# A change to a kernel

A Trainium2 kernel in Tile. Each change is traced through the code before it is run; then its result is given, and at the end why.

## The inputs

From the reference program:

~~~python
D_MODEL = 2048
BATCH = 1
SEQ = 512
DEPTH = 1
CHUNK = 64
Q_BLOCK = 128
EPS = 1e-6
CONV_WIDTH = 1024
CONV_K = 3
MLA_HEADS = 16
Q_LORA = 512
KV_LORA = 512
QK_NOPE = 128
QK_ROPE = 64
V_HEAD = 128
MLA_WIDTH = MLA_HEADS * V_HEAD
ROPE_THETA = 10000.0
MEM_TOKENS = 256
MEM_HEADS = 4
MEM_HEAD_DIM = 256
MEM_WIDTH = MEM_HEADS * MEM_HEAD_DIM
IN_SPLITS = (
    CONV_WIDTH, CONV_WIDTH, CONV_WIDTH, CONV_WIDTH,
    Q_LORA, KV_LORA, QK_ROPE, MLA_WIDTH,
    MEM_WIDTH, MEM_WIDTH,
    D_MODEL, D_MODEL, D_MODEL,
)
IN_WIDTH = sum(IN_SPLITS)
kernel_name = "hybrid_conv_mla_memory_block"
_drawn_inputs = setup_inputs
def setup_inputs(seed: int = 0) -> dict:
    key = jax.random.key(seed)
    ks = jax.random.split(key, 24)
    f32 = jnp.float32
    def w(k, shape, fan_in):
        return jax.random.normal(k, shape, f32) * (fan_in ** -0.5)
    def gain(k, shape):
        return 1.0 + 0.02 * jax.random.normal(k, shape, f32)
    x = jax.random.normal(ks[0], (BATCH, SEQ, D_MODEL), f32)
    offsets = jax.random.randint(ks[1], (BATCH, 1), 0, 64, dtype=jnp.int32) * CHUNK
    positions = (offsets + jnp.arange(SEQ, dtype=jnp.int32)[None, :]).astype(jnp.int32)
    mem = jax.random.normal(ks[2], (BATCH, MEM_TOKENS, D_MODEL), f32)
    L = DEPTH
    return {
        "x": x,
        "positions": positions,
        "mem": mem,
        "norm_g": gain(ks[3], (L, D_MODEL)),
        "w_in": w(ks[4], (L, D_MODEL, IN_WIDTH), D_MODEL),
        "conv_w": w(ks[5], (L, CONV_K, CONV_WIDTH), CONV_K),
        "w_conv_out": w(ks[6], (L, CONV_WIDTH, D_MODEL), CONV_WIDTH),
        "mla_q_norm_g": gain(ks[7], (L, Q_LORA)),
        "w_uq": w(ks[8], (L, Q_LORA, MLA_HEADS * (QK_NOPE + QK_ROPE)), Q_LORA),
        "mla_kv_norm_g": gain(ks[9], (L, KV_LORA)),
        "w_ukv": w(ks[10], (L, KV_LORA, MLA_HEADS * (QK_NOPE + V_HEAD)), KV_LORA),
        "mla_qn_nope_g": gain(ks[11], (L, QK_NOPE)),
        "mla_qn_rope_g": gain(ks[12], (L, QK_ROPE)),
        "mla_kn_nope_g": gain(ks[13], (L, QK_NOPE)),
        "mla_kn_rope_g": gain(ks[14], (L, QK_ROPE)),
        "w_mla_out": w(ks[15], (L, MLA_WIDTH, D_MODEL), MLA_WIDTH),
        "mem_norm_g": gain(ks[16], (L, D_MODEL)),
        "w_mem_kv": w(ks[17], (L, D_MODEL, 2 * MEM_WIDTH), D_MODEL),
        "mem_qn_g": gain(ks[18], (L, MEM_HEAD_DIM)),
        "mem_kn_g": gain(ks[19], (L, MEM_HEAD_DIM)),
        "w_mem_out": w(ks[20], (L, MEM_WIDTH, D_MODEL), MEM_WIDTH),
        "w_o": w(ks[21], (L, D_MODEL, D_MODEL), D_MODEL),
    }
def setup_inputs(seed=0):
    import zlib
    import numpy as np
    out = dict(_drawn_inputs(seed))
    spreads = {}
    factors = {'norm_g': 4.709,
     'mla_q_norm_g': 42.467,
     'mla_kv_norm_g': 50.678,
     'mla_qn_nope_g': 48.624,
     'mla_qn_rope_g': 64.0,
     'mla_kn_nope_g': 49.142,
     'mla_kn_rope_g': 64.0,
     'mem_norm_g': 43.198,
     'mem_qn_g': 44.11,
     'mem_kn_g': 46.175}
    for name, (base, spread) in spreads.items():
        noise = np.random.default_rng([zlib.crc32(name.encode()), seed]).standard_normal(out[name].shape)
        drawn = base * np.exp(spread * noise) if base else spread * noise
        out[name] = __import__('jax').numpy.asarray(drawn.astype(out[name].dtype))
    for name, factor in factors.items():
        out[name] = (out[name] * factor).astype(out[name].dtype)
    return out
~~~

## The kernel

This version passes the check below. Parts that the changes do not touch are left out, as marked.

~~~python
from collections import defaultdict
from contextlib import ExitStack
import numpy as np
import concourse.bacc as bacc
import concourse.bass as bass
import concourse.tile as tile
from concourse import mybir
from concourse.bass_utils import run_bass_kernel_spmd
F32 = mybir.dt.float32
F32R = mybir.dt.float32r
I32 = mybir.dt.int32
AF = mybir.ActivationFunctionType
ALU = mybir.AluOpType
AX = mybir.AxisListType
P = 128
S = 512
D = 2048
KB = D // P
NTB = S // P
HS = S // 2
# ... lines 21 to 28 left out
KC = 2
ORDER_FIRST = "ppppp0p0p0p1p1p0p1"
ORDER = "pp0Lppp01pp01pp01p"
ORDER_LAST = "0p0p1pLp0p1p0p1p1"
# ... lines 33 to 39 stand in the diff
def parts_of(value, bits, n):
    out = []
    for _ in range(n):
# ... lines 43 to 51 left out
def r32(ap):
    return ap.bitcast(F32)
# ... lines 54 to 56 left out
    def tile(self, shape, dtype, name, tag=None, **kw):
        n = 4 * int(np.prod(shape[1:]))
        if n < LINE:
            return self.small.tile(shape, dtype, name=name, tag=tag or f"{self.name}_{name}",
                                   bufs=4 if tag else 1)
        if n % LINE:
            assert len(shape) == 2
            full = [shape[0], -(-n // LINE) * LINE // 4]
            return self.pool.tile(full, dtype, name=name, tag=tag or name, **kw)[:, :shape[1]]
        return self.pool.tile(shape, dtype, name=name, tag=tag or name, **kw)
def body(ctx, tc, a, out):
    nc = tc.nc
    act, vec, pool = nc.scalar, nc.vector, nc.gpsimd
    small = ctx.enter_context(tc.tile_pool(name="small", bufs=1))
    def open_pool(name, side="left", bufs=1):
        es = ExitStack()
        p = es.enter_context(tc.tile_pool(name=name, bufs=bufs, side=side, reuse_waits="tile"))
        return Lines(p, small, name), es.close
    const = Lines(ctx.enter_context(tc.tile_pool(name="const", bufs=1)), small, "const")
    wpool = Lines(ctx.enter_context(tc.tile_pool(name="wts", bufs=2)), small, "wts")
    small.tile([P, SMALL_FILL], F32, name="fill")
# ... lines 78 to 87 stand in the diff
            vec.tensor_tensor(out=lo, in0=src, in1=r32(hi), op=ALU.subtract)
        else:
            vec.scalar_tensor_tensor(out=lo, in0=src, scalar=g, in1=r32(hi),
                                     op0=ALU.mult, op1=ALU.subtract)
    def load_w(src, n, cut=False):
        raw = wpool.tile([P, KC, 512], F32, tag="raw", name="raw", bufs=4)
        raw = raw.rearrange("p k n -> p (k n)")[:, :KC * n]
# ... lines 95 to 98 left out
    def weights(raw, n, cut=False):
        hi = wpool.tile([P, KC, 512], F32R, tag="whi", name="whi")
        lo = wpool.tile([P, KC, 512], F32R, tag="wlo", name="wlo")
        hi = hi.rearrange("p k n -> p (k n)")[:, :KC * n]
        lo = lo.rearrange("p k n -> p (k n)")[:, :KC * n]
# ... lines 104 to 109 left out
    def mm3(o, s, m, start, stop, shared=False):
        nc.tensor.matmul(o, lhsT=s[0], rhs=m[0], start=start, stop=False, skip_group_check=shared)
        nc.tensor.matmul(o, lhsT=s[0], rhs=m[1], start=False, stop=False, skip_group_check=shared)
        nc.tensor.matmul(o, lhsT=s[1], rhs=m[0], start=False, stop=stop, skip_group_check=shared)
    def dense(src, n, xT, mode, tag, nblk=4):
        banks = [bank(tag) for _ in range(nblk)]
        for _ in dense_steps(banks, src, n, xT, mode):
            pass
        return banks
    def dense_steps(banks, src, n, xT, mode, before=None, nk=None, fine=False, cut=False, ahead=()):
        raws = {}
        nblk, nch = len(banks), (nk or len(xT)) // KC
# ... lines 122 to 146 left out
        vec.tensor_scalar(out=t, in0=ss, scalar1=scale, scalar2=eps, op0=ALU.mult, op1=ALU.add)
        pool.tensor_tensor(out=r, in0=t, in1=mhalf[:, :n], op=ALU.pow)
        return r
    def transpose4(src, tag="aux"):
# ... lines 151 to 156 left out
    ident = const.tile([P, P], F32, name="ident")
# ... lines 158 to 163 left out
    pht, close_ht = open_pool("ht", "left")
# ... lines 165 to 200 left out
        vec.tensor_scalar(out=v, in0=b[:, :2], scalar1=1.0 / D, scalar2=EPS, op0=ALU.mult, op1=ALU.add)
        pool.tensor_tensor(out=mr, in0=v, in1=mhalf[:, :2], op=ALU.pow)
        vec.tensor_scalar(out=me, in0=v, scalar1=EPS, scalar2=None, op0=ALU.mult)
# ... lines 204 to 221 left out
        rows = pst.tile([P, NTB, P], F32, name="xrows")
# ... lines 223 to 228 left out
            xs = pst.tile([P, S], F32, tag="xs", name="xs", bufs=2)
# ... lines 230 to 237 left out
    for grp in range(4):
        banks = [bank("acc") for _ in range(2)]
        for c, _ in enumerate(dense_steps(banks, a["w_mem_kv"][grp], 512, mT, "T", nk=KB, cut=grp == 0,
                                          before=memory_chunk if grp == 0 else None)):
# ... lines 242 to 282 left out
    for _ in making:
# ... lines 284 to 304 left out
        vec.tensor_scalar(out=ang[:, i, :], in0=invf, scalar1=pos_f[:, i:i + 1], scalar2=None, op0=ALU.mult)
    T0 = 2.0 * np.pi
    T1 = 4096.0 * T0
# ... lines 308 to 313 left out
        vec.tensor_scalar(out=o, in0=i, scalar1=inv, scalar2=MAGIC, op0=ALU.mult, op1=ALU.add)
        vec.tensor_scalar(out=o, in0=o, scalar1=-MAGIC, scalar2=None, op0=ALU.add)
    def less(o, i, n, c):
        vec.scalar_tensor_tensor(out=o, in0=n, scalar=-c, in1=i, op0=ALU.mult, op1=ALU.add)
# ... lines 318 to 330 left out
    vec.tensor_scalar(out=ang, in0=ang, scalar1=3.1415925, scalar2=-3.1415925, op0=ALU.min, op1=ALU.max)
# ... lines 332 to 335 left out
    vec.tensor_tensor(out=cs, in0=cs, in1=cs, op=ALU.mult)
    vec.tensor_scalar(out=cs, in0=cs, scalar1=-2.0, scalar2=1.0, op0=ALU.mult, op1=ALU.add)
    for n, (nm, p) in enumerate((("q", pc), ("k", pcr))):
# ... lines 339 to 361 left out
    def latent(banks, src, n, mode="T"):
        for _ in dense_steps(banks, src, n, hT, mode):
# ... lines 364 to 372 left out
    banks = [bank("acc") for _ in range(NTB)]
    for _ in latent(banks, a["w_ckv0"], 288):
# ... lines 375 to 387 left out
    banks = [bank("aux") for _ in range(NTB)]
    for _ in latent(banks, a["w_ckv1"], 288):
# ... lines 390 to 396 left out
        vec.tensor_tensor(out=s2[:, 0:1], in0=css[i][:, 0:1], in1=css[i][:, 1:2], op=ALU.add)
        vec.tensor_scalar(out=s2[:, 0:1], in0=s2[:, 0:1], scalar1=1.0 / 8.0, scalar2=None, op0=ALU.mult)
# ... lines 399 to 401 left out
        vec.tensor_scalar(out=e, in0=s2[:, 0:1], scalar1=1.0 / 64, scalar2=EPS, op0=ALU.mult, op1=ALU.add)
        vec.tensor_scalar(out=e, in0=e, scalar1=EPS, scalar2=None, op0=ALU.mult)
        kscale.append((r[:, 0:1], e))
        vec.tensor_scalar(out=krn[:, i, :], in0=b[:, 224:288], scalar1=r[:, 1:2], scalar2=None, op0=ALU.mult)
# ... lines 406 to 425 left out
        acc = None
# ... lines 427 to 437 left out
        vec.tensor_scalar(out=qe, in0=b[:, :NTB], scalar1=1.0 / 512, scalar2=EPS, op0=ALU.mult, op1=ALU.add)
        vec.tensor_scalar(out=qe, in0=qe, scalar1=EPS, scalar2=None, op0=ALU.mult)
# ... lines 440 to 447 left out
        banks = [bank(vbank) for _ in range(NTB)]
# ... lines 449 to 470 left out
        banks = [bank("acc") for _ in range(NTB)]
# ... lines 472 to 488 left out
        vec.tensor_tensor(out=qd, in0=qa, in1=qb, op=ALU.add)
    res0 = []
    first = project(0, res0, "aux")
# ... lines 492 to 505 left out
        pair = parts(pa, f"pt3{i}", 256)
# ... lines 507 to 527 left out
        ps = []
# ... lines 529 to 566 left out
        for j, (q0, hi, lo) in enumerate(pts):
# ... lines 568 to 586 left out
    late = None
# ... lines 588 to 590 left out
    for grp in range(NG):
# ... lines 592 to 610 left out
    pht, close_ht = open_pool("ht2", "right")
    for k in (15, 14, 11, 10, 9, 8, 13, 12):
        late_blocks[k] = pht.tile([P, 2, S], F32R, name=f"hU{k}")
    for _ in pj:
        pass
    class Chunk:
        def __init__(self, us, prep, mm, lead=2, pre=None):
# ... lines 618 to 621 left out
    plan, at, phases = [], defaultdict(list), defaultdict(list)
    todo, spare, force, patient = [], [], set(), set()
    now, seq = [-3], [0]
    def later(delay, us, fn):
        seq[0] += 1
        todo.append((now[0] + delay, seq[0], us, fn))
    room_of = {"y": 4, "r0": 1, "r1": 1, "m": 8}
    used = defaultdict(int)
    def when(c, tag, fn):
        def hook():
            if used[tag] >= room_of[tag]:
                when(now[0] + 1, tag, fn)
            else:
# ... lines 635 to 640 stand in the diff
        raws_free.remove(k)
        if k == "W":
            return k, wpool.tile([P, KC, 512], dtype, tag="raw", name=name, bufs=4)
        return k, psw.tile([P, KC, 512], dtype, tag="raw", name=name, bufs=6)
    def when_raw(c, n, kind, fn):
        def hook():
            if len(raws_free if kind is None else [k for k in raws_free if k == kind]) < n:
                when_raw(now[0] + 1, n, kind, fn)
            else:
                fn()
        at[c].append(hook)
    def freed(tag, n=1):
        used[tag] -= n
        assert used[tag] >= 0, tag
# ... lines 655 to 696 left out
    def piece(fn, *tiles, by=None):
        def run_():
            fn()
        run_.ready = lambda: all(t() is not None for t in tiles)
        if by is not None:
            run_.by = by
        return run_
    psw = pres = ppq = None
    npart = [0]
    def parts_tile():
        p = wpool
        if psw is not None:
            p = wpool if npart[0] % 3 < 2 else psw
            npart[0] += 1
# ... lines 711 to 724 stand in the diff
            hold = {}
            def load(hold=hold, c=c):
                t = take_raw("W")[1].rearrange("p k n -> p (k n)")
                nc.sync.dma_start(t, src[c])
                hold["raw"] = t
            def prep(hold=hold):
                hi, lo = parts_tile()
                split(hold["raw"], hi, lo)
                raws_free.append("W")
# ... lines 734 to 745 stand in the diff
        return first, banks
    PRODUCTS = (("P1", "X", "00"), ("P7", "Y", "T3"), ("P5", "Z", "T1"), ("P6", "W", "T2"),
                ("P2", "X", "10"), ("P4", "Y", "T4"), ("P3", "Z", "11"))
    def pair(t):
        return t.rearrange("p (b t) -> p b t", b=2)
    PLAIN_ORDER = [(n, ch) for n in range(7) for ch in range(2)]
    HALVES_ORDER = [(n, ch) for ch in range(2) for n in range(4)] + PLAIN_ORDER[8:]
    def block_group(src, tokens, consume, loads=(-8, -7, -3, -2), add=None, halves=False):
        first = len(plan)
        w, kinds, bk, sc = {}, {}, {}, {}
        loaded = [0, 2, 4, 1, 3, 5, 6, 7] if halves else list(range(8))
        def load():
            for _ in range(2):
                i = loaded.pop(0)
                kinds[i], t = take_raw()
                w[i] = t.rearrange("p k n -> p (k n)")
                nc.sync.dma_start(w[i], src[i])
# ... lines 763 to 775 left out
                sc["r1"] = pres.tile([P, 2, S], F32, tag="r1", name="r1")
                vec.tensor_tensor(out=sc["r1"][:, :, HS:], in0=pair(sc["u"]), in1=pair(sc["v"]), op=ALU.add)
            def c00():
                used["r0"] += 1
                sc["r0"] = pres.tile([P, 2, S], F32, tag="r0", name="r0")
# ... lines 781 to 784 left out
                        vec.tensor_tensor(out=sc["r0"][:, nb, :HS], in0=bk["X"][:, nb * HS:(nb + 1) * HS],
                                          in1=add[nb][:, :HS], op=ALU.add)
            def c10():
                vec.tensor_tensor(out=sc["r1"][:, :, :HS], in0=pair(bk["Y"]), in1=pair(sc["u"]), op=ALU.add)
            def c01():
                vec.tensor_tensor(out=sc["r0"][:, :, HS:], in0=pair(bk["Z"]), in1=pair(sc["u"]), op=ALU.add)
# ... lines 791 to 797 left out
                    vec.tensor_tensor(out=sc["r1"][:, nb], in0=sc["r1"][:, nb], in1=add[2 + nb], op=ALU.add)
# ... lines 799 to 804 left out
                "P5": [(0, 0.69, lambda: vec.tensor_tensor(out=sc["v"], in0=bk["Z"], in1=sc["v"], op=ALU.add))],
                "P6": [(0, 0.69, lambda: vec.tensor_tensor(out=sc["u"], in0=bk["W"], in1=sc["u"], op=ALU.add)),
                       (0, 0.69, c11)],
# ... lines 808 to 810 left out
        for n, ch in HALVES_ORDER if halves else PLAIN_ORDER:
                name, bn, xn = PRODUCTS[n]
                hold = {}
                def pre(name=name, ch=ch, hold=hold):
# ... lines 815 to 818 left out
                    else:
                        hold["s"] = o = w01 if name == "P5" else w00
                        i0, i1, op = {"P5": lambda: (w01, w[4 + ch], ALU.add), "P6": lambda: (w01, w00, ALU.subtract),
# ... lines 822 to 824 left out
                def prep(name=name, ch=ch, hold=hold):
                    src_ = hold["s"] if "s" in hold else w[{"P1": 0, "P4": 4, "P2": 6}[name] + ch]
                    hi, lo = parts_tile()
                    split(src_, hi, lo)
                    done_raw(*{"P5": (2 + ch,), "P4": (4 + ch,), "P3": (ch,)}.get(name, ()))
                    hold["w"] = tuple(t.rearrange("p (k n) -> p k n", k=4) for t in (hi, lo))
# ... lines 831 to 840 stand in the diff
                        cols = slice(nb * P, (nb + 1) * P)
                        for kp in range(4):
                            mm3(o, (hi[:, kp, cols], lo[:, kp, cols]), tokens[4 * ch + kp][xn],
                                opens and nb == 0 and kp == 0, ch == 1 and kp == 3, True)
                k = Chunk(2.88, prep, mm, 2, pre if name in ("P7", "P5", "P6", "P3") else None)
# ... lines 846 to 852 stand in the diff
            kinds[i], t = take_raw()
            w[i] = t.rearrange("p k n -> p (k n)")
            nc.sync.dma_start(w[i], src[i])
        order = [(name, ch) for ch in range(4) for name in ("P1", "P7", "P5", "P6")]
        order += [("P4", ch) for ch in range(4)]
        order += [(name, ch) for ch in range(4) for name in ("P2", "P3")]
        for ch in range(4):
            for b in range(3):
                when_raw(max(-3, first + max(4 * ch + b // 2 - early, -3 if early < 6 else -9)), 1, None,
                         lambda i=4 * b + ch: load(i))
            when_raw(first + 20 + 2 * ch - 6, 1, None, lambda i=12 + ch: load(i))
        def after(name):
            def u():
                used["r0"] += 1
                sc["u"] = pres.tile([P, 2, S], F32, tag="r0", name="u2")
                for tb in range(2):
                    act.activation(sc["u"][:, tb], bk["X"][tb], AF.Copy)
# ... lines 870 to 874 left out
            def add(o, i0, i1):
                return [(0, 0.69, piece(lambda tb=tb: vec.tensor_tensor(out=o(tb), in0=i0(tb), in1=i1(tb), op=ALU.add),
                                        by=len(plan) + 9 if i0 is su else end + 1)) for tb in range(2)]
            end = first + max(i for i, (n, _) in enumerate(order) if n == name)
# ... lines 879 to 881 left out
                    "P5": lambda: add(sv, ps("Z"), sv),
                    "P6": lambda: add(su, ps("W"), su) + add(sv, su, sv) + results("11", sv, None, None),
# ... lines 884 to 886 left out
        for name, ch in order:
            bn, xn = {n: (b, x) for n, b, x in PRODUCTS}[name]
            hold = {}
            def pre(name=name, ch=ch, hold=hold):
                w00, w01 = w[ch], w[4 + ch]
                if name == "P7":
                    hold["s"] = psw.tile([P, KC, 512], F32, tag="s3", name="s3", bufs=2).rearrange("p k n -> p (k n)")
                    vec.tensor_tensor(out=hold["s"], in0=w00, in1=w01, op=ALU.subtract)
                else:
                    hold["s"] = o = w01 if name == "P5" else w00
                    i0, i1, op = {"P5": lambda: (w01, w[8 + ch], ALU.add), "P6": lambda: (w01, w00, ALU.subtract),
                                  "P3": lambda: (w[12 + ch], w00, ALU.subtract)}[name]()
                    vec.tensor_tensor(out=o, in0=i0, in1=i1, op=op)
            def prep(name=name, ch=ch, hold=hold):
                src_ = hold["s"] if "s" in hold else w[{"P1": 0, "P4": 8, "P2": 12}[name] + ch]
                hi, lo = parts_tile()
                split(src_, hi, lo)
                raws_free.extend(kinds[i] for i in {"P5": (4 + ch,), "P4": (8 + ch,), "P3": (ch, 12 + ch)}.get(name, ()))
# ... lines 905 to 912 stand in the diff
                    for k in range(KC):
                        x = tokens[KC * ch + k][xn]
                        mm3(bk[bn][tb], (x[0][:, cols], x[1][:, cols]), tuple(t[:, k] for t in hold["w"]),
                            opens and k == 0, ch == 3 and k == KC - 1, True)
            k = Chunk(2.72, prep, mm, 2, pre if name in ("P7", "P5", "P6", "P3") else None)
            if ch == 3:
# ... lines 919 to 927 stand in the diff
    def sums_of(e, o, t1, then=lambda: None):
        t = pres.tile([P, S], F32, tag="u", name="t32")
        t4 = pres.tile([P, HS], F32, tag="v", name="t4", bufs=1)
# ... lines 931 to 936 left out
    def split_sums(t, t4, f):
        split(pair(t), f[:, 0, :2], f[:, 1, :2])
        split(t4, f[:, 0, 2], f[:, 1, 2])
    def build(p, tokens, eo, tag):
        hd = {}
        def sums():
            e, o = hd["eo"] = eo()
            t = hd["t"] = pres.tile([P, S], F32, tag="u", name="t32")
            vec.tensor_tensor(out=t[:, :HS], in0=o[:, HS:], in1=e[:, HS:], op=ALU.subtract)
            vec.tensor_tensor(out=e[:, HS:], in0=e[:, HS:], in1=e[:, :HS], op=ALU.subtract)
            vec.tensor_tensor(out=t[:, HS:], in0=t[:, :HS], in1=e[:, :HS], op=ALU.add)
# ... lines 948 to 965 stand in the diff
    mydram = dram.tile([8, P, S], F32, name="mydram")
    def y_tile(src):
        t = pres.tile([P, S], F32, tag="y", name="y", bufs=4)
        nc.sync.dma_start(t, src)
        return t
    ppq, close_q = open_pool("memq", "left")
    heads = {}
    def query_parts(grp, banks):
        def one(i):
            h, f = divmod(i, 2)
            hd = heads.setdefault(2 * grp + h, {"q": []})
# ... lines 977 to 1074 left out
        def gate(i):
            vec.tensor_tensor(out=ys[i], in0=banks[i], in1=ys[i], op=ALU.mult)
            later(1, 0, lambda: stored(i))
# ... lines 1078 to 1114 left out
        def sums():
            f = f_tile(p)
            tx[p] = operands(xt[p], xt[p + 8], f)
            if p % 4 == 0:
                t1s["tile"] = take_raw("p")[1]
            t1 = t1s["tile"].rearrange("p k n -> p (k n)")[:, (p % 4) * HS:(p % 4 + 1) * HS]
            t1s[p] = t1
            hold["t"] = sums_of(hold["eo"][:, 0], hold["eo"][:, 1], t1)
            hold["f"] = f
            if 2 <= p < 6:
                raws_free.append("p")
            else:
                freed(f"r{p % 2}")
# ... lines 1128 to 1148 left out
        def consume(half, r):
            wc = G_CONV + 3 * cb
            if half:
                def silu():
                    keep["bz"] = r()
                    act.activation(r()[:, 1], r()[:, 1], AF.Silu)
                return [(1, 0, silu)]
            def cu():
                used["y"] += 1
                keep["cu"] = pres.tile([P, S], F32, tag="y", name="cu", bufs=4)
                vec.tensor_tensor(out=keep["cu"], in0=r()[:, 0], in1=r()[:, 1], op=ALU.mult)
            def tap(n):
                cv, u = r()[:, 0, 2 - n:], keep["cu"][:, :S - 2 + n]
                if n == 2:
                    act.activation(cv, u, AF.Copy, scale=g(wc + 2))
                else:
                    vec.scalar_tensor_tensor(out=cv, in0=u, scalar=g(wc + n), in1=cv, op0=ALU.mult, op1=ALU.add)
                if n == 0:
                    freed("y")
            def times(nb):
                vec.tensor_tensor(out=r()[:, 0], in0=r()[:, 0], in1=keep["bz"][:, nb], op=ALU.mult)
            return [(0, 0.69, cu), (1, 0, lambda: tap(2)), (1, 0.75, lambda: tap(1)), (1, 0.75, lambda: tap(0)),
                    (2, 0.69, lambda: times(0)), (2, 0.69, lambda: times(1)),
                    (4, 0, lambda: nc.scalar.dma_start(adram[8 + cb], r()[:, 0]))]
# ... lines 1173 to 1175 left out
        def load(i):
            ys[i] = y_tile(ydram[4 * grp + i])
        for i in (2, 3, 0, 1):
            when(first + 6, "y", lambda i=i: load(i))
        def gate(r, nb, i):
            vec.tensor_tensor(out=r[:, nb], in0=r[:, nb], in1=ys[i], op=ALU.mult)
            freed("y")
        def consume(half, r):
            out_ = []
            for nb in range(2):
                i = 2 * half + nb
                out_ += [(1, 0, lambda nb=nb: act.activation(r()[:, nb], r()[:, nb], AF.Silu)),
                         (1, 0.69, lambda nb=nb, i=i: gate(r(), nb, i)),
                         (3, 0, lambda nb=nb, i=i: nc.scalar.dma_start(adram[16 + 4 * grp + i], r()[:, nb]))]
            return out_
        return consume
    def gate_group(j0):
        def consume(half, r):
            out_ = []
            for nb in range(2):
                out_ += [(1, 0, lambda nb=nb: act.activation(r()[:, nb], r()[:, nb], AF.Sigmoid)),
# ... lines 1197 to 1202 stand in the diff
            block_group(a["w_conv"][cb], tx, conv_group(cb), AFTER_PLAIN, halves=True)
        else:
# ... lines 1205 to 1214 stand in the diff
            t = take_raw("W", "araw")[1]
            for k in range(KC):
                nc.sync.dma_start(t[:, k], adram[n0 + KC * c + k])
            raws[c] = t
# ... lines 1219 to 1227 left out
        for c in range(4):
            when_raw(first + (-4, -2, 0, 1)[c], 1, "W", lambda c=c: load(c))
            for k in range(KC):
# ... lines 1231 to 1237 stand in the diff
                when(c, "y", lambda i=i: sgs.append(y_tile(gdram[gate + j + i])))
            plan[-1].done = [(d if gates is None else d - (g0 + nch - first), us, fn) for i in range(n // P)
                             for d, us, fn in result(j + i, lambda i=i: banks[i],
# ... lines 1241 to 1252 left out
    def mem_result(j, b, sg):
        def store():
            nc.scalar.dma_start(mdram[j], sg())
# ... lines 1256 to 1262 stand in the diff
            eo = pres.tile([P, 2, S], F32, tag=f"r{p % 2}", name="eo")
            for i in range(2):
                nc.sync.dma_start(eo[:, i], adram[16 + p + 8 * i])
# ... lines 1266 to 1331 stand in the diff
            n, t = int(name[0]), int(name[1])
            xs[name, tb] = y_tile(a["xrow"][2 * t + tb][:, 1024 * grp + 512 * n:1024 * grp + 512 * (n + 1)])
        for c, name in ((9, "11"), (13, "10"), (18, "00"), (20, "01")):
            for tb in range(2):
                when(first + c, "y", lambda name=name, tb=tb: load(name, tb))
        def results(name, o, i0, i1):
            n, t = int(name[0]), int(name[1])
            y = lambda tb: xs.get((name, tb))
            inx = o is not None
            def add(a0, a1, tb):
                vec.tensor_tensor(out=o(tb) if inx else y(tb), in0=a0(tb), in1=a1(tb), op=ALU.add)
            def store(tb, eng):
                eng.dma_start(out[2 * t + tb][:, 1024 * grp + 512 * n:1024 * grp + 512 * (n + 1)],
                              o(tb) if inx else y(tb))
                if not inx:
                    freed("y")
            out_ = []
            for tb in range(2):
# ... lines 1350 to 1357 left out
                else:
                    out_ += [(0, 0.69, piece(lambda tb=tb: add(i0, y, tb), x,
                                             by=first + (27 if name == "00" else 20)))]
# ... lines 1361 to 1368 left out
            end = grp == 1 and name in ("00", "01")
            for tb in range(2):
                out_ += [(0 if end else 2, 0, lambda tb=tb: store(tb, nc.sync if end and tb else nc.scalar))]
# ... lines 1372 to 1383 stand in the diff
    close_r()
    close_sw()
    close_f()
# ... lines 1387 to 1396 left out
def two_by_two(w, cols, near=False):
    w = np.concatenate([w[:, c0:c0 + n] for c0, n in cols], axis=1)
    if near:
        w = w.reshape(8, 2, P, 512).transpose(1, 0, 2, 3)
# ... lines 1401 to 1409 stand in the diff
def layout(inp):
    i = {k: np.asarray(v) for k, v in inp.items()}
    w_in = i["w_in"][0]
# ... lines 1413 to 1431 left out
    a["w_ckv0"] = chunks(w_in, [(4608, 288)])
    a["w_ckv1"] = chunks(w_in, [(4608 + 288, 288)])
    a["w_uq"] = groups(i["w_uq"][0], 0, 3072, 384)
# ... lines 1435 to 1441 stand in the diff
    a["w_conv_out"] = groups(i["w_conv_out"][0], 0, 1536)
# ... lines 1443 to 1451 stand in the diff
    arrays = layout(inputs)
    nc = bacc.Bacc("TRN2", target_bir_lowering=False, num_devices=1)
    aps = {k: nc.dram_tensor(f"in_{k}", v.shape, mybir.dt.from_np(v.dtype), kind="ExternalInput").ap()
# ... lines 1455 to 1460 left out
~~~

## The check

Each version is built for the chip and then run in the instruction-level simulator with its race detector on. The run must end, and the outputs must be finite and agree with the reference within bounds. A version can fail by a data race, a semaphore race, a deadlock, NaN or inf, wrong values, a read of memory that it has not written, or a refusal by the build. The simulator fills memory that was never written with NaN and refuses most reads of bytes that still belong to an earlier tile. Tile gives a tile its slot at its first write; tiles of one tag take their slots in the order in which the code first writes them, while other ready work may be reordered; a deadlock over slots is found when the kernel is built.

## Change 1, to the kernel above

~~~diff
--- before.py
+++ after.py
@@ -33,7 +33,7 @@
 LOAD_X = (6, 7, 8, 9, 10, 11, 12, 13)
 MAKE_H = 17
 LINE = 512
-SMALL_FILL = 48
+SMALL_FILL = 16
 TOP_FILL = 120
 G_NORM, G_MEM, G_Q, G_KV, G_QN, G_KN, G_MQ, G_MK, G_CONV, G_END = (
     0, 16, 32, 36, 40, 41, 42, 44, 46, 70)
@@ -78,10 +78,14 @@
     top = ctx.enter_context(tc.tile_pool(name="top", bufs=1, side="right"))
     top.tile([P, TOP_FILL], F32, name="topfill")
     dram = ctx.enter_context(tc.tile_pool(name="dram", bufs=1, space=bass.MemoryType.DRAM))
-    psum = ctx.enter_context(tc.tile_pool(name="ps", bufs=4, space=bass.MemoryType.PSUM))
+    psum = ctx.enter_context(tc.tile_pool(name="ps", bufs=2, space=bass.MemoryType.PSUM))
     ctx.enter_context(tc.manual_schedule(engines={mybir.EngineType.SP}))
+    turns = defaultdict(int)
+    def bank_of(tag):
+        return psum.tile([P, 512], F32, tag=tag, name=tag)
     def bank(tag):
-        return psum.tile([P, 512], F32, tag=tag, name=tag)
+        turns[tag] += 1
+        return bank_of(f"{tag}{turns[tag] % 2}")
     def split(src, hi, lo, g=None):
         act.activation(hi, src, AF.Copy, scale=1.0 if g is None else g)
         if g is None:
@@ -635,6 +639,14 @@
                 used[tag] += 1
                 fn()
         at[c].append(hook)
+    def in_turn(tag, loads):
+        def hook():
+            while loads and loads[0][0] <= now[0] and used[tag] < room_of[tag]:
+                used[tag] += 1
+                loads.pop(0)[1]()
+            if loads:
+                at[max(loads[0][0], now[0] + 1)].append(hook)
+        at[loads[0][0]].append(hook)
     raws_free = ["W"] * 4
     def take_raw(kind=None, name="raw", dtype=F32):
         k = raws_free[0] if kind is None else kind
@@ -711,14 +723,16 @@
         hi, lo = (p.tile([P, KC, 512], F32R, tag=t, name=t, bufs=2 if p is wpool else 1).rearrange(
             "p k n -> p (k n)") for t in ("whi", "wlo"))
         return hi, lo
-    tags = [0]
+    pairs = ["aux0", "aux1", "acc0", "acc1"]
+    def take_pairs(n):
+        t = pairs[:n]
+        pairs[:] = pairs[n:] + t
+        return t
     def next_banks(n=4, tag=None):
         if tag is not None:
-            tags[0] = ("aux", "acc").index(tag)
-        else:
-            tags[0] += 1
-        return [bank("acc" if tags[0] % 2 else "aux") for _ in range(n)]
-    def plain_group(src, nch, kc, n, xs, early=4, lead=2, tag=None):
+            return [bank(tag) for _ in range(n)]
+        return [bank_of(t) for t in take_pairs(n // 2) for _ in range(2)]
+    def plain_group(src, nch, kc, n, xs, early=4, lead=2, tag=None, mode="F"):
         banks = []
         first = len(plan)
         for c in range(nch):
@@ -734,12 +748,14 @@
                 hold["w"] = tuple(t.rearrange("p (k n) -> p k n", k=kc) for t in (hi, lo))
             def mm(hold=hold, c=c):
                 if c == 0:
-                    banks.extend(next_banks(n // P, tag))
+                    banks.extend(next_banks(n // P if mode == "F" else NTB, tag))
                 hi, lo = hold["w"]
-                for i in range(n // P):
+                for i in range(len(banks)):
                     for k in range(kc):
                         cols = slice(i * P, (i + 1) * P)
-                        mm3(banks[i], (hi[:, k, cols], lo[:, k, cols]), xs(c * kc + k),
+                        x, w = xs(c * kc + k), (hi[:, k], lo[:, k])
+                        s, m = (w, x) if mode == "F" else (x, w)
+                        mm3(banks[i], (s[0][:, cols], s[1][:, cols]), m,
                             c == 0 and k == 0, c == nch - 1 and k == kc - 1)
             k = Chunk(5.44, prep, mm, lead)
             when_raw(max(-3, k.index - early), 1, "W", load)
@@ -831,10 +847,9 @@
                 def mm(ch=ch, bn=bn, xn=xn, hold=hold):
                     opens = bn not in bk
                     if not bk:
-                        tags[0] += 1
-                        bk["tag"] = "acc" if tags[0] % 2 else "aux"
+                        bk["pairs"] = take_pairs(2)
                     if opens:
-                        bk[bn] = bank(bk["tag"])
+                        bk[bn] = bank_of(bk["pairs"]["XYZW".index(bn) // 2])
                     hi, lo = hold["w"]
                     for nb in range(2):
                         o = bk[bn][:, nb * HS:(nb + 1) * HS]
@@ -846,7 +861,7 @@
                 if ch:
                     k.done = results(name)
         return first
-    def block_group_t(src, tokens, results, tags_, early=6):
+    def block_group_t(src, tokens, results, early=6):
         first = len(plan)
         w, kinds, bk, sc = {}, {}, {}, {}
         def load(i):
@@ -905,8 +920,11 @@
                 hold["w"] = tuple(t.rearrange("p (k n) -> p k n", k=KC) for t in (hi, lo))
             def mm(name=name, ch=ch, bn=bn, xn=xn, hold=hold):
                 opens = bn not in bk
+                if not bk:
+                    bk["pairs"] = take_pairs(4)
+                    pairs[:] = [bk["pairs"][i] for i in (3, 1, 0, 2)]
                 if opens:
-                    bk[bn] = [bank(tags_["XYZW".index(bn)]) for _ in range(2)]
+                    bk[bn] = [bank_of(bk["pairs"]["XYZW".index(bn)]) for _ in range(2)]
                 last = name in ("P2", "P3", "P4", "P6")
                 for tb in range(2):
                     cols = slice(tb * P, (tb + 1) * P)
@@ -919,9 +937,11 @@
                 k.done = after(name)
         return first
     def operands(b0, b1, f):
-        return {"00": (b0[:, 0, :HS], b0[:, 1, :HS]), "T1": (b0[:, 0, HS:], b0[:, 1, HS:]),
-                "10": (b1[:, 0, :HS], b1[:, 1, :HS]), "11": (b1[:, 0, HS:], b1[:, 1, HS:]),
-                "T3": (f[:, 0, 0], f[:, 1, 0]), "T2": (f[:, 0, 1], f[:, 1, 1]), "T4": (f[:, 0, 2], f[:, 1, 2])}
+        d = {"00": (b0[:, 0, :HS], b0[:, 1, :HS]), "T1": (b0[:, 0, HS:], b0[:, 1, HS:]),
+             "T3": (f[:, 0, 0], f[:, 1, 0]), "T2": (f[:, 0, 1], f[:, 1, 1]), "T4": (f[:, 0, 2], f[:, 1, 2])}
+        if b1 is not None:
+            d.update({"10": (b1[:, 0, :HS], b1[:, 1, :HS]), "11": (b1[:, 0, HS:], b1[:, 1, HS:])})
+        return d
     pf = None
     def f_tile(p):
         return pf.tile([P, 2, 3, HS], F32R, name=f"f{p}")
@@ -948,18 +968,18 @@
         def evens():
             hd["f"] = f_tile(p)
             hd["b0"] = block()[0]
-            hd["b1"] = pht.tile([P, 2, S], F32R, name=f"hU{p + 8}")
-            tokens[p] = operands(hd["b0"], hd["b1"], hd["f"])
+            tokens[p] = operands(hd["b0"], None, hd["f"])
             split(hd["eo"][0], hd["b0"][:, 0], hd["b0"][:, 1])
         def forms():
-            t4 = hd["t4"] = pres.tile([P, HS], F32, tag="v", name="t4", bufs=1)
+            t4 = pres.tile([P, HS], F32, tag="v", name="t4", bufs=1)
             vec.tensor_tensor(out=t4, in0=hd["eo"][1][:, :HS], in1=hd["t"][:, HS:], op=ALU.subtract)
-            split(pair(hd["t"]), hd["f"][:, 0, :2], hd["f"][:, 1, :2])
+            split_sums(hd["t"], t4, hd["f"])
         def odds():
-            split(hd["t4"], hd["f"][:, 0, 2], hd["f"][:, 1, 2])
-            split(hd["eo"][1], hd["b1"][:, 0], hd["b1"][:, 1])
+            b1 = pht.tile([P, 2, S], F32R, name=f"hU{p + 8}")
+            tokens[p] = operands(hd["b0"], b1, hd["f"])
+            split(hd["eo"][1], b1[:, 0], b1[:, 1])
             freed(tag)
-        return [(1.26, sums), (0.69, evens), (1.11, forms), (1.11, odds)]
+        return [(1.26, sums), (0.69, evens), (1.53, forms), (0.69, odds)]
     adram = dram.tile([32, P, S], F32, name="adram")
     gdram = dram.tile([48, P, S], F32, name="gdram")
     mdram = dram.tile([KB, P, S], F32, name="mdram")
@@ -1197,6 +1217,36 @@
                          (2, 0, lambda nb=nb: nc.scalar.dma_start(gdram[j0 + 2 * half + nb], r()[:, nb]))]
             return out_
         return consume
+    def rows(j, name, tb):
+        return 4 * (2 * j + int(name[0])) + 2 * int(name[1]) + tb
+    def gate_rows(n0, grp):
+        first = len(plan)
+        def results(name, o, i0, i1):
+            ts = {}
+            def made(tb):
+                if o is not None:
+                    vec.tensor_tensor(out=o(tb), in0=i0(tb), in1=i1(tb), op=ALU.add) if i0 is not None else None
+                    ts[tb] = o(tb)
+                    return
+                used["y"] += 1
+                ts[tb] = pres.tile([P, S], F32, tag="y", name="gy", bufs=4)
+                if i1 is None:
+                    act.activation(ts[tb], i0(tb), AF.Sigmoid)
+                else:
+                    vec.tensor_tensor(out=ts[tb], in0=i0(tb), in1=i1(tb), op=ALU.add)
+            def sigmoid(tb):
+                act.activation(ts[tb], ts[tb], AF.Sigmoid)
+            def store(tb):
+                nc.scalar.dma_start(gdram[n0 + rows(grp, name, tb)], ts[tb])
+                if o is None:
+                    freed("y")
+                elif tb:
+                    freed({"11": "r1", "01": "r0"}[name])
+            out_ = [(0, 0 if i1 is None else 0.69, piece(lambda tb=tb: made(tb), by=first + 29)) for tb in range(2)]
+            if not (o is None and i1 is None):
+                out_ += [(1, 0, lambda tb=tb: sigmoid(tb)) for tb in range(2)]
+            return out_ + [(2, 0, lambda tb=tb: store(tb)) for tb in range(2)]
+        return results
     AFTER_PLAIN = (-3, -2, -1, 0)
     for cb in range(8):
         if cb == 0:
@@ -1205,10 +1255,12 @@
             block_group(a["w_conv"][cb], tx, conv_group(cb))
     for grp in range(4):
         block_group(a["w_mlaz"][grp], tx, mlaz_group(grp, len(plan)))
-    for n, nm in enumerate(("w_gmem", "w_gconv", "w_gmla")):
-        for grp in range(4):
-            block_group(a[nm][grp], tx, gate_group(16 * n + 4 * grp))
-    def projection(weights_, n0, gate, result, halves=None, gates=None):
+    for grp in range(4):
+        block_group(a["w_gconv"][grp], tx, gate_group(16 + 4 * grp))
+    for n, nm in ((0, "w_gmem"), (2, "w_gmla")):
+        for grp in range(2):
+            block_group_t(a[nm][grp], tx, gate_rows(16 * n, grp))
+    def projection(weights_, n0, gate, result, halves=None, gates=None, mode="F"):
         first = len(plan)
         acts, raws = [], {}
         def load(c):
@@ -1231,7 +1283,7 @@
                 at[first + (-2, -1, 1, 2)[c]].append(
                     lambda n=KC * c + k: later(0, 0.69, piece(lambda: parts_(n), lambda: raws.get(n // KC))))
         def group(src, nch, kc, n, j):
-            g0, banks = plain_group(src, nch, kc, n, lambda k: acts[k], early=3)
+            g0, banks = plain_group(src, nch, kc, n, lambda k: acts[k], early=3, mode=mode)
             sgs = []
             for i in range(n // P):
                 c = g0 + nch - 2 if gates is None else first + gates[(j + i) // 2]
@@ -1256,7 +1308,7 @@
             freed("y")
         return [(0, 0.69, piece(lambda: vec.tensor_tensor(out=sg(), in0=b(), in1=sg(), op=ALU.mult), sg)),
                 (1, 0, store)]
-    first = projection(a["w_mem_out"], 0, 0, mem_result)
+    first = projection(a["w_mem_out"], 0, 0, mem_result, mode="T")
     ta = [None] * 8
     for p in range(8):
         def load(p=p):
@@ -1266,66 +1318,102 @@
             spare.extend(build(p, ta, lambda: (eo[:, 0], eo[:, 1]), f"r{p % 2}"))
         when(first + 3 + 3 * p // 2, f"r{p % 2}", load)
     at[len(plan)].append(flush_spare)
-    def mla_group(grp, first):
+    def mla_rows(grp):
+        first = len(plan)
         ys = {}
-        def load(half, nb, k):
-            j = 4 * grp + 2 * half + nb
-            ys[half, nb, k] = y_tile(mdram[j] if k else gdram[32 + j])
-        for half in (1, 0):
-            for nb in range(2):
-                for k in range(2):
-                    when(first + (16, 8)[half], "y", lambda half=half, nb=nb, k=k: load(half, nb, k))
-        def merge(r, half, nb, k):
-            vec.tensor_tensor(out=r[:, nb], in0=r[:, nb], in1=ys[half, nb, k], op=(ALU.mult, ALU.add)[k])
-            freed("y")
-        def consume(half, r):
+        def load(name, tb, k):
+            ys[name, tb, k] = y_tile((mdram if k else gdram[32:])[rows(grp, name, tb)])
+        in_turn("y", [(first + c, lambda name=name, tb=tb, k=k: load(name, tb, k))
+                      for c, name in ((12, "11"), (16, "10"), (20, "00"), (24, "01"))
+                      for k in range(2) for tb in range(2)])
+        def results(name, o, i0, i1):
+            y = lambda tb, k: (lambda: ys.get((name, tb, k)))
+            end = first + {"11": 20, "10": 28, "00": 29, "01": 30}[name]
+            inx = o is not None
             out_ = []
-            for nb in range(2):
-                for k in range(2):
-                    out_.append((1 if half else 3, 0.69, piece(lambda nb=nb, k=k: merge(r(), half, nb, k),
-                                                               lambda nb=nb, k=k: ys.get((half, nb, k)))))
-                out_.append((3 if half else 5, 0,
-                             lambda nb=nb: nc.scalar.dma_start(mdram[4 * grp + 2 * half + nb], r()[:, nb])))
-            return out_
-        return consume
-    for grp in range(4):
-        args = dict(loads=AFTER_PLAIN, halves=True) if grp == 0 else {}
-        block_group(a["w_mla_out"][grp], ta, mla_group(grp, len(plan)), **args)
+            for tb in range(2):
+                def sums(tb=tb):
+                    t = o(tb) if inx else i0(tb)
+                    vec.tensor_tensor(out=t, in0=i0(tb), in1=i1(tb), op=ALU.add)
+                def gate(tb=tb):
+                    t = ys[name, tb, 0]
+                    vec.tensor_tensor(out=o(tb) if inx else t, in0=o(tb) if inx else i0(tb), in1=t, op=ALU.mult)
+                    if inx:
+                        freed("y")
+                def merge(tb=tb):
+                    t = o(tb) if inx else ys[name, tb, 0]
+                    vec.tensor_tensor(out=t, in0=t, in1=ys[name, tb, 1], op=ALU.add)
+                    freed("y")
+                if i1 is not None:
+                    out_.append((0, 0.69, piece(sums, by=end)))
+                out_ += [(0, 0.69, piece(gate, y(tb, 0), **({} if inx else dict(by=end)))),
+                         (0, 0.69, piece(merge, y(tb, 1)))]
+            def store(tb):
+                nc.scalar.dma_start(mdram[rows(grp, name, tb)], o(tb) if inx else ys[name, tb, 0])
+                if not inx:
+                    freed("y")
+                elif tb:
+                    freed({"11": "r1", "01": "r0"}[name])
+            return out_ + [(3, 0, lambda tb=tb: store(tb)) for tb in range(2)]
+        return results
+    for grp in range(2):
+        block_group_t(a["w_mla_out"][grp], ta, mla_rows(grp), 6 if grp else 5)
     to = [None] * 8
     ms = {}
-    GATES, SUMS = (4, 4, 7, 7, 10, 12, 13, 14), (4, 4, 7, 7, 10, 11, 12, 13)
-    TIMES, ADDS, FORMS = (5, 5, 8, 8, 12, 12, 14, 16), (5, 5, 8, 8, 12, 12, 14, 16), (7, 7, 10, 10, 12, 14, 14, 16)
+    GATES = (4, 4, 7, 7, 10, 12, 13, 14)
+    TIMES, FORMS = (5, 5, 8, 8, 12, 12, 14, 16), (7, 7, 10, 10, 14, 14, 16, 20)
     def conv_result(j, b, sg):
         p = j // 2
         m = lambda: ms[p][:, j % 2] if p in ms else None
         def add():
-            if p in (0, 1, 2, 3, 5):
-                nc.gpsimd.dma_start(out=m(), in_=sg(), accum_op=ALU.add)
-            else:
-                vec.tensor_tensor(out=m(), in0=m(), in1=sg(), op=ALU.add)
+            nc.gpsimd.dma_start(out=m(), in_=sg(), accum_op=ALU.add)
             freed("y")
         need = conv_first + 16 + 4 * (p // 2)
         out_ = [(TIMES[p], 0.69, piece(lambda: vec.tensor_tensor(out=sg(), in0=b(), in1=sg(), op=ALU.mult), sg,
                                        by=conv_first + TIMES[p] + 1)),
-                (ADDS[p], 0 if p in (0, 1, 2, 3, 5) else 0.69, piece(add, m, by=conv_first + ADDS[p] + 1))]
+                (TIMES[p], 0, piece(add, m, by=conv_first + TIMES[p] + 1))]
         if j % 2:
-            out_ += [(FORMS[p], cost, piece(fn, by=need))
-                     for cost, fn in build(p, to, lambda: (ms[p][:, 0], ms[p][:, 1]), "r1" if p == 7 else "m")]
+            late = conv_first + 36 + p // 2
+            for n, (cost, fn) in enumerate(build(p, to, lambda: (ms[p][:, 0], ms[p][:, 1]), "r1" if p == 7 else "m")):
+                last = n == 3 and p in (4, 5, 6)
+                out_ += [(FORMS[p] + (14 if last else 0), cost, piece(fn, by=late if last else need))]
         return out_
-    def load_m(p):
-        if p < 7:
-            t = pht.tile([P, 2, S], F32R, tag=f"hU{p + 9}", name="eo")
-            t = r32(t)
-        else:
-            t = pres.tile([P, 2, S], F32, tag="r1", name="eo")
-        for i in range(2):
-            nc.sync.dma_start(t[:, i], mdram[2 * p + i])
-        ms[p] = t
+    ASKED, TURNED = (0, 3, 7, 11), (3, 7, 10, 13)
+    def turn_sums(n):
+        hold, bs = [], []
+        def ask():
+            for i in range(2):
+                t = r32(f_tile(2 * n + i))
+                for q in range(2):
+                    v = t[:, q].rearrange("p a t -> p (a t)")[:, :S]
+                    nc.sync.dma_start(v, mdram[4 * n + 2 * i + q])
+                    hold.append(v)
+        def turn():
+            spot = 1 if n == 3 else 0
+            for f in range(4):
+                b = bank_of(pairs[spot + f // 2])
+                for i in range(NTB):
+                    nc.tensor.transpose(out=b[:, i * P:(i + 1) * P], in_=hold[i][:, f * P:(f + 1) * P], identity=ident)
+                bs.append(b)
+                later(0, 0, piece(lambda f=f: copy(f), by=first + TURNED[n]))
+        def copy(f):
+            p = 2 * n + f // 2
+            if f % 2 == 0:
+                tag = "m" if p < 7 else "r1"
+                used[tag] += 1
+                assert used[tag] <= room_of[tag]
+                if p < 7:
+                    ms[p] = r32(pht.tile([P, 2, S], F32R, tag=f"hU{p + 9}", name="eo"))
+                else:
+                    ms[p] = pres.tile([P, 2, S], F32, tag="r1", name="eo")
+            act.activation(ms[p][:, f % 2], bs[f], AF.Copy)
+        at[first + ASKED[n]].append(ask)
+        phases[first + TURNED[n]].append(turn)
     conv_first = first = len(plan)
     projection(a["w_conv_out"], 8, 16, conv_result, a["w_conv_last"], GATES)
-    for p in range(8):
-        when(first + SUMS[p], "r1" if p == 7 else "m", lambda p=p: load_m(p))
-    def out_group(grp, tags_, early):
+    for n in range(4):
+        turn_sums(n)
+    def out_group(grp, early):
         first = len(plan)
         xs = {}
         def load(name, tb):
@@ -1372,12 +1460,11 @@
             if inx:
                 out_ += [(0 if end else 2, 0, lambda: freed({"11": "r1", "01": "r0"}[name]))]
             return out_
-        block_group_t(a["w_o"][grp], to, results, tags_, early)
+        block_group_t(a["w_o"][grp], to, results, early)
     start = len(plan)
     patient.update(range(start - 4, start + 12))
-    names = ["acc" if tags[0] % 2 else "aux", "aux" if tags[0] % 2 else "acc"]
-    out_group(0, (names[1], names[0], names[1], names[0]), 5)
-    out_group(1, (names[0], names[0], names[1], names[1]), 6)
+    out_group(0, 5)
+    out_group(1, 6)
     with tc.manual_schedule(engines={mybir.EngineType.Activation, mybir.EngineType.DVE, mybir.EngineType.PE,
                                      mybir.EngineType.Pool}):
         drive()
@@ -1401,9 +1488,11 @@
     w = w.reshape(2, 2, 4, P, 2, HS)
     w = np.stack([w[k, :, :, :, n] for k, n in ((0, 0), (0, 1), (1, 1), (1, 0))])
     return np.ascontiguousarray(w.transpose(0, 1, 3, 2, 4)).reshape(8, P, 4 * HS)
-def two_by_two_t(w):
-    w = w.reshape(4, 2, 2, P, 2, 512)
-    w = np.stack([w[:, :, k, :, n] for k, n in ((0, 0), (0, 1), (1, 1), (1, 0))])
+def two_by_two_t(w, near=False):
+    if near:
+        w = w.reshape(8, 2, P, 1024).transpose(1, 0, 2, 3)
+    w = w.reshape(2, 4, 2, P, 2, 512)
+    w = np.stack([w[k, :, :, :, n] for k, n in ((0, 0), (0, 1), (1, 1), (1, 0))])
     return np.ascontiguousarray(w.transpose(0, 1, 3, 2, 4)).reshape(16, P, 1024)
 def per_partition(v):
     return np.asarray(v).reshape(-1, P).T
@@ -1435,7 +1524,7 @@
     a["w_ukv"] = groups(i["w_ukv"][0], 0, 4096)
     a["w_memq"] = groups(w_in, 7232, 1024)
     a["w_memz"] = groups(w_in, 8256, 1024)
-    a["w_gmem"] = np.stack([two_by_two(w_in, [(13376 + i * 512, 512)]) for i in range(4)])
+    a["w_gmem"] = np.stack([two_by_two_t(w_in[:, 13376 + i * 1024:13376 + (i + 1) * 1024]) for i in range(2)])
     a["w_mem_out"] = groups(i["w_mem_out"][0], 0, 2048)
     a["w_conv"] = np.stack([two_by_two(w_in, [(c * 1024 + b * P, P) for c in (0, 2, 1, 3)]) for b in range(8)])
     a["w_gconv"] = np.stack([two_by_two(w_in, [(9280 + i * 512, 512)]) for i in range(4)])
@@ -1443,9 +1532,9 @@
     a["w_conv_last"] = np.stack([i["w_conv_out"][0][:, c:c + HS].reshape(2, 4, P, HS).transpose(0, 2, 1, 3)
                                  .reshape(2, P, 4 * HS) for c in (1536, 1536 + HS)])
     a["w_mlaz"] = np.stack([two_by_two(w_in, [(5184 + i * 512, 512)]) for i in range(4)])
-    a["w_gmla"] = np.stack([two_by_two(w_in, [(11328 + i * 512, 512)]) for i in range(4)])
-    a["w_mla_out"] = np.stack([two_by_two(i["w_mla_out"][0], [(k * 512, 512)]) for k in range(4)])
-    a["w_o"] = np.stack([two_by_two_t(i["w_o"][0][:, k * 1024:(k + 1) * 1024]) for k in range(2)])
+    a["w_gmla"] = np.stack([two_by_two_t(w_in[:, 11328 + i * 1024:11328 + (i + 1) * 1024]) for i in range(2)])
+    a["w_mla_out"] = np.stack([two_by_two_t(i["w_mla_out"][0][:, k * 1024:(k + 1) * 1024]) for k in range(2)])
+    a["w_o"] = np.stack([two_by_two_t(i["w_o"][0][:, k * 1024:(k + 1) * 1024], near=True) for k in range(2)])
     a["xrow"] = np.ascontiguousarray(i["x"][0].reshape(NTB, P, D))
     return a
 def kernel(**inputs):
~~~

### Trace

1. The hunks, in order.
   - `SMALL_FILL` goes from 48 to 16, so the `small` filler shrinks.
   - `psum` goes to `bufs=2`. `bank(tag)` alternates `tag1`/`tag0`, and `bank_of` takes an exact tag.
   - `in_turn` is new: ordered loads on counter `used["y"]`.
   - `take_pairs`, `next_banks` and `plain_group(mode)` choose bank tags and matmul roles.
   - `block_group` and `block_group_t` take pairs.
   - `operands` accepts `b1=None`.
   - `build` moves the `hU{p+8}` tile to `odds` and the t4 split to `forms`.
   - `gate_rows` makes the memory and MLA gates in token rows, in `gdram`.
   - `projection(mode)` runs `w_mem_out` with `mode="T"`.
   - `mla_rows` replaces `mla_group`.
   - `turn_sums` replaces `load_m`: f tiles, PE transposes, copies into `ms[p]`.
   - `conv_result` has new delays, with late odds for p = 4, 5, 6.
   - `out_group` loses its tags.
   - The host layouts for `w_gmem`, `w_gmla` and `w_mla_out` change; the call for `w_o` gains `near=True`.

2. PSUM count. Tags aux0, aux1, acc0 and acc1 with two slots each give 8 tiles of [128,512] fp32. One tile is 2 KiB, one bank, and the Trainium skill's PSUM page gives 8 banks. `bank("aux")` four times takes aux1, aux0, aux1, aux0, two slots of each. The total equals the old 2 tags × 4, so space closes.

3. `take_pairs`. It starts at `[aux0, aux1, acc0, acc1]`. The first `take_pairs(2)` returns aux0, aux1 and leaves acc0, acc1, aux0, aux1. `block_group` gives X and Y the first pair and Z and W the second, so each tag holds two banks. In `block_group_t`, four names times two banks use all eight. The reordering `(3, 1, 0, 2)` permutes four distinct tags, so no tag is lost. For n = 256, `take_pairs(1)` yields two banks, as `n // P` = 2 needs. Closed.

4. `mode="T"`. Is the matmul legal? Stationary is `s[0][:, cols]`, 128 token columns of an activation. Moving is `hi[:, k]`, up to 512 columns. The output is [128,512], one bank. `len(banks)` is `NTB` = 4, so all 512 tokens are covered. Bank i then holds token block i of feature block grp, stored at `mdram[4*grp+i]`.

5. Do the gates agree with that layout? `rows(j, name, tb)` is 4·(2j + n) + 2t + tb: feature block 2j+n, token block 2t+tb. For j=0, "00" the rows are 0, 1. For j=0, "11" they are 6, 7. For j=1, "11" they are 14, 15. `gdram[n0 + rows]` uses n0 = 0 and 32, and the convolution gates stay at 16 to 31. The readers are `gdram[gate + j + i]` with gate 0, and `gdram[32:][rows]`. The indices agree.

6. `turn_sums`. `hold[2i+q]` is `mdram[4n+2i+q]`, token block 2i+q of feature block n. The f tile row has 3·256 = 768 words, and 512 are used. A transpose of `hold[i][:, f*P:(f+1)*P]` into `b[:, i*P:(i+1)*P]` gives feature tile 4n+f over 512 tokens. It is copied to `ms[2n + f//2][:, f%2]`, where `load_m` used to place `mdram[2p+i]`. Input, output and identity are fp32 and the output is in PSUM. Values close.

7. Are the sums in DRAM before `ask`? Blocks 2 and 3 belong to `mla_rows(1)`, whose 28 chunks end at conv_first − 1. Its "01" store is due four steps after its last chunk, about conv_first + 3. The asks for n = 2 and 3 are at +7 and +11. The scheduler's treatment of late pieces is left out, but the printed margins are positive.

8. `build` with `b1=None`. `evens` publishes operands without "10" and "11", and `odds` adds them. P1, P7, P5, P6 and P4 use 00, T3, T1, T2 and T4. Only P2 and P3 use "10" and "11", from chunk 20 of the `w_o` group, which is conv_first + 36. The `late = conv_first + 36 + p // 2` deadline matches that. The reads close for the tokens.

9. Slots of `hU`. `b1 = pht.tile([P, 2, S], F32R, name=f"hU{p + 8}")` uses its name as tag. `open_pool("ht2", "right")` leaves `bufs=1`, so each tag has one slot. `ms[p]` for p < 7 is `tag=f"hU{p+9}"`:
   - ms[0] in hU9, ms[3] in hU12, ms[4] in hU13, ms[5] in hU14, ms[6] in hU15.
   - to[0] odds in hU8, to[1] in hU9, to[5] in hU13, to[6] in hU14, to[7] in hU15.
   
   So odds(p) takes the slot of ms[p−1]. The last read of ms[p−1] is `split(hd["eo"][1], ...)` inside odds(p−1). The chain requires odds in ascending p. Does the new timing keep that?

10. The delays are `FORMS[p] + (14 if last else 0)` with `last = n == 3 and p in (4, 5, 6)`. FORMS = (7, 7, 10, 10, 14, 14, 16, 20). Odds are therefore due at 7, 7, 10, 10 for p = 0 to 3, at 28, 28, 30 for p = 4, 5, 6, and at 20 for p = 7. `plan[-1].done` subtracts `g0 + nch - first`, so these delays count from the start of the projection whichever group finishes. For p = 6 the group ends near chunk 13, and odds(6) lands near conv_first + 29. For p = 7 it ends near chunk 15, and odds(7) lands near conv_first + 19.

11. Could odds(7) be held back until after odds(6)? Its `by` is `need = conv_first + 16 + 4 * (7 // 2)` = conv_first + 28. That of odds(6) is conv_first + 36 + 3 = +39, and its earliest step is about +29. Even waiting for its deadline, odds(7) is issued first. Its `piece` names no tiles, so `ready` is always true and cannot hold it. The lines that pick from `todo` are left out, but the printed due step and deadline both put p = 7 ahead.

12. The consequence. odds(7) runs `act.activation(hi, ...)` as the first write of to[7]'s hU15. The only hU15 slot belongs to ms[6]. It is released after its last accessor, and odds(6)'s ScalarE and VectorE reads of `ms[6][:, 1]` are still to come. The drive runs under `manual_schedule` for Activation and DVE, so code order is queue order. The Trainium skill's PSUM page calls those queues strict FIFO. The ScalarE write waits for a read that stands behind it on ScalarE. That is a cycle.

13. Could the reads of ms[6] be over earlier? sums(6) rewrites the even half and reads both halves, evens(6) splits the even half, and forms(6) reads `eo[1][:, :HS]`. Odds(6) still splits all of `eo[1]`. ms[6] is not in `pres`; only p = 7 is. No other slot exists under tag hU15. The cycle stands.

14. Remaining places. For p = 5 and 6 the late odds follow in order (28, 28, 30), so hU13 and hU14 are free in time. The `near=True` layout takes rows of tile 2k + parity into the matching half, as `to[p]` pairs even and odd tiles. No other fault appears in the printed lines.

15. Weighing. Layouts, banks and DRAM indices agree. The one fault is the slot order of hU15: to[7]'s odd block is asked for about ten steps before ms[6]'s last read, both on in-order engines. A deadlock over slots at build time is the forecast.

Verdict before the run: it deadlocks (chance of passing: 9 in 100).

### Result

The version deadlocked.

~~~text
DeadlockException: Deadlock detected!
Tile raw_20055 (needed by I-20056, InstDMACopy from kernel.py::870) is waiting for a slot of tag 'raw' (without tag= or offset=, a tile's tag is its name) of pool 'wts' (bufs=4); all of that tag's slots are held by raw_19505, raw_19509, raw_19615, raw_20016.
Tile hU15_19933 (needed by I-19934, InstActivation from kernel.py::90) is waiting for a slot of tag 'hU15' (without tag= or offset=, a tile's tag is its name) of pool 'ht2' (bufs=1); all of that tag's slots are held by eo_19535.
If the tiles on a line above must be live at the same time, raise bufs= for their tag or give some of them another tag.
  line 1546, in kernel: with tile.TileContext(nc, schedule_with_timeline_sim=True) as tc, ExitStack() as ctx:
~~~

## Trying a fix

Steps 9 to 12 found it: `hU15_19933`, written by `InstActivation` I-19934, is `to[7]`'s odd block; holder `eo_19535` is `ms[6]`, whose last reads stand behind it. The wait of `raw_20055` is likely a consequence. The postponed odds of p = 4, 5, 6 must precede odds(7).

~~~diff
--- before.py
+++ after.py
@@ -1374,8 +1374,6 @@
                 (TIMES[p], 0, piece(add, m, by=conv_first + TIMES[p] + 1))]
         if j % 2:
-            late = conv_first + 36 + p // 2
-            for n, (cost, fn) in enumerate(build(p, to, lambda: (ms[p][:, 0], ms[p][:, 1]), "r1" if p == 7 else "m")):
-                last = n == 3 and p in (4, 5, 6)
-                out_ += [(FORMS[p] + (14 if last else 0), cost, piece(fn, by=late if last else need))]
+            out_ += [(FORMS[p], cost, piece(fn, by=need))
+                     for cost, fn in build(p, to, lambda: (ms[p][:, 0], ms[p][:, 1]), "r1" if p == 7 else "m")]
         return out_
     ASKED, TURNED = (0, 3, 7, 11), (3, 7, 10, 13)
~~~

Odds now fall due with `FORMS`, 14, 14, 16 and 20 for p = 4 to 7, under deadlines 24, 24, 28 and 28 from `conv_first`, so each `hU` slot is released before its next writer. Postponing odds(7) instead would hold `r1` into the output group, which likely needs it near 29. No space is added. The left-out scheduler and faults after the old stopping point, values included, remain the risk. Chance of passing: 77 in 100.

The patched version passed the check.

The run confirms that the date of the postponed `odds` was the fault: without it the build finishes and every check passes. The patched version was not run on a chip. The patch cures the fault for the check. It gives up one part of the change, the later splits of p = 4, 5 and 6; the rest stays. That `r1` would otherwise be needed near 29 was a guess at left-out lines and was not tested.

## Why change 1 failed

The rule that decides the case comes from the check's description and the message: a tile takes its slot at its first write, and a one-slot tag stays taken until its holder's last use is done. Where that last use and the next tile's first write stand on one engine that keeps the code's order, as on ScalarE here, the last use must therefore be issued first; on different engines it must not depend, directly or through other work, on anything that waits behind that write.

The kernel before the change shared these tags in the same way. Its undelayed `FORMS`, (7, 7, 10, 10, 12, 14, 14, 16), never decrease, and neither do the deadlines `need`, so the pieces of p = 6 fell due before those of p = 7 and had no later deadline; the lines that pick from `todo` are left out.

On a chip. The build stops while the instructions are being ordered, so no program exists and nothing reaches a chip.

The trace in hindsight. The forecast was right. Step 10's dates, with step 9's slot map and step 12's queue order, decide it. Steps 7 and 11 leaned on left-out scheduler lines. The result settles step 11's doubt, since `odds` of 7 did come first, and the patched version's pass bears out step 7's DRAM timing for that version. The trace did not foresee the `raw` wait; it is gone in the patched version, which fits a follow-on. The runs showed no second fault.

To carry over. When a change moves some pieces of a chain whose tiles reuse the slots of a tag, list for each slot its holder's last uses and its next first write. Check that no such use stands behind that write on one in-order engine, or depends on work that does.
